# A change to a kernel

A Trainium2 kernel in Tile. Each change is traced through the code before it is run; then its result is given, and at the end why.

## The inputs

From the reference program:

~~~python
D_MODEL = 1024
BATCH = 1
SEQ = 256
DEPTH = 1
N_META = 16
CONV_CH = 512
CONV_KERNEL = 31
RWKV_WIDTH = 512
RWKV_HEAD = 64
RWKV_HEADS = RWKV_WIDTH // RWKV_HEAD
RANK_W = 64
RANK_A = 64
RANK_G = 128
N_BRANCH = 2
SHIFT_TOTAL = 3 * RWKV_WIDTH + RANK_W + RANK_A + RANK_G
IN_SPLITS = [CONV_CH, 2 * CONV_CH, 2 * CONV_CH + SHIFT_TOTAL]
IN_TOTAL = 2 * CONV_CH + SHIFT_TOTAL + N_BRANCH * D_MODEL
RWKV_SPLITS = [RWKV_WIDTH, 2 * RWKV_WIDTH, 3 * RWKV_WIDTH, 3 * RWKV_WIDTH + RANK_W, 3 * RWKV_WIDTH + RANK_W + RANK_A]
PEER_HEADS = 8
PEER_NKEYS = 128
PEER_EXPERTS = PEER_NKEYS * PEER_NKEYS
PEER_DHALF = 128
PEER_TOPK = 16
TOK_BLOCK = 256
RMS_EPS = 1e-6
LN_EPS = 1e-5
GN_EPS = 64e-5
DEPTH_2 = 2
N_MEM = 256
GLA_HEADS = 6
GLA_DK = 64
GLA_DV = 128
GLA_K = GLA_HEADS * GLA_DK
GLA_V = GLA_HEADS * GLA_DV
GLA_GATE_RANK = 16
GLA_TAU = 16.0
GLA_CHUNK = 64
SB_HEADS = 12
SB_DIM = 64
SB_W = SB_HEADS * SB_DIM
SB_BLOCK = 128
MEM_HEADS = 4
MEM_DIM = 64
PEER_KEYS = 128
def setup_inputs(seed=0):
    out = dict(first_inputs(seed))
    for name, value in second_inputs(seed + 1).items():
        if name != "x":
            out[name + "_2"] = value
    return out
def setup_inputs(seed=0):
    import zlib
    import numpy as np
    out = dict(_drawn_inputs(seed))
    spreads = {}
    factors = {'g_mix': 2.885,
     'conv_b': 2.915,
     'conv_ln_g': 3.823,
     'conv_ln_b': 3.883,
     'w_up': 6.371,
     'k_k': 3.321,
     'k_a': 2.985,
     'gn_g': 4.021,
     'gn_b': 4.138,
     'g_final': 4.083,
     'mem_2': 3.422,
     'a_b_gate_2': 4.829,
     'a_head_g_2': 4.441,
     'a_w_mem_kv_2': 3.774,
     'b_w_mem_kv_2': 4.361}
    for name, (base, spread) in spreads.items():
        noise = np.random.default_rng([zlib.crc32(name.encode()), seed]).standard_normal(out[name].shape)
        drawn = base * np.exp(spread * noise) if base else spread * noise
        out[name] = __import__('jax').numpy.asarray(drawn.astype(out[name].dtype))
    for name, factor in factors.items():
        out[name] = (out[name] * factor).astype(out[name].dtype)
    return out
~~~

## The kernel

This version passes the check below. Parts that the changes do not touch are left out, as marked.

~~~python
from contextlib import ExitStack, nullcontext
import concourse.bass as bass
import concourse.tile as tile
from concourse import mybir
F32 = mybir.dt.float32
F32R = mybir.dt.float32r
U32 = mybir.dt.uint32
I32 = mybir.dt.int32
AF = mybir.ActivationFunctionType
OP = mybir.AluOpType
AX = mybir.AxisListType
PSUM = bass.MemoryType.PSUM
TAIL = 3
PACE = 1
RAW, PARTS = 4, 3
FMIN = -3.4028234663852886e38
RMS_EPS, LN_EPS, GN_EPS = 1e-6, 1e-5, 64e-5
def offsets(spec):
    o, n = {}, 0
    for name, w in spec:
        o[name] = slice(n, n + w)
        n += w
    return o, n
VEC1 = [("g_mix", 8), ("g_ffn", 8), ("conv_b", 4), ("conv_ln_g", 4), ("conv_ln_b", 4), ("mu", 14), ("w0", 4),
        ("a0", 4), ("k_k", 4), ("k_a", 4), ("r_k", 4), ("gn_g", 4), ("gn_b", 4), ("conv_w", 124)]
# ... lines 26 to 29 left out
class Net:
    def __init__(self, ctx, nc, tc):
        self.nc, self.tc = nc, tc
        self.cst = ctx.enter_context(tc.tile_pool(name="cst", bufs=1))
        self.sp = ctx.enter_context(tc.tile_pool(name="sp", bufs=PARTS))
        self.xp = ctx.enter_context(tc.tile_pool(name="xp", bufs=1))
        self.ps = ctx.enter_context(tc.tile_pool(name="ps", bufs=2, space=PSUM))
        iota_i = self.sp.tile([128, 128], I32, tag="raw", name="iota_i", bufs=RAW)
# ... lines 38 to 40 left out
        col_i = self.sp.tile([128, 1], I32, tag="raw", name="col_i", bufs=RAW)
        nc.gpsimd.iota(col_i, pattern=[[0, 1]], base=0, channel_multiplier=1)
        self.col = self.cst.tile([128, 1], F32, name="col")
        nc.vector.tensor_copy(self.col, col_i)
        self.ident = self.cst.tile([128, 128], F32, name="ident")
        self.ready = nc.vector.tensor_scalar(self.ident, self.iota, self.col, None, op0=OP.is_equal)
        self.vec2 = self.mark = None
        self.los = []
# ... lines 49 to 55 left out
            self.eps[e] = t
        warm = self.cst.tile([128, 1], F32, name="warm")
        nc.scalar.activation(warm, self.eps[RMS_EPS], AF.Sqrt)
    def stream(self, ap, n=1024):
        nc = self.nc
        raw = self.sp.tile([128, n], F32, tag="raw", name="raw", bufs=RAW)
        nc.sync.dma_start(raw, ap)
        self.chore(self.share)
        hi = self.sp.tile([128, n], F32R, tag="hi", name="hi")
# ... lines 65 to 71 stand in the diff
        while self.due >= 1 and self.chores:
            self.chores.pop(0)()
            self.due -= 1
        self.due = min(self.due, 1.0)
    def clear(self, G):
        assert not self.chores
        v = G.rearrange("(p n) o -> p (n o)", p=128).rearrange("p (i r n) -> p i r n", r=2, n=256)
        z = self.zero[:, None, :].to_broadcast([128, 2, 256])
        for i in range(32):
            self.chores.append(lambda d=v[:, i]: self.nc.sync.dma_start(d, z))
    def behind(self):
        return self.tc.issue_after(self.mark.ins) if self.mark is not None else nullcontext()
    def split(self, hi, lo, src):
        nc = self.nc
        nc.scalar.copy(hi, src)
        nc.vector.tensor_tensor(lo, src, hi.bitcast(F32), op=OP.subtract)
    def mm3(self, out, lh, ll, rh, rl, start, stop):
        mm = self.nc.tensor.matmul
        mm(out, lh, rh, start=start, stop=False)
        mm(out, lh, rl, start=False, stop=False)
        mm(out, ll, rh, start=False, stop=stop)
    def mm8(self, out, hi, lo, xh, xl):
        for i, (l, r) in enumerate(((hi, xh), (hi, xl), (lo, xh))):
# ... lines 95 to 97 left out
    def proj_T(self, wblk, xh, xl, n):
        hi, lo = self.stream(wblk)
        pa = self.ps.tile([128, 512], F32, tag="a", name="pz", bufs=4)
        if self.mark is not None:
            self.mm8(pa[:, :n], hi, lo, xh, xl)
            return pa[:, :n]
        for c in range(8):
            s = slice(c * 128, c * 128 + 128)
            self.mm3(pa[:, :n], hi[:, s], lo[:, s], xh[:, c], xl[:, c], c == 0, c == 7)
        return pa[:, :n]
    def proj_T4(self, wblk, xh, xl):
        hi, lo = self.stream(wblk)
        pa = self.ps.tile([128, 2, 256], F32, tag="a", name="pz4", bufs=4)
        for j in range(2):
            for c in range(4):
                s = slice((j * 4 + c) * 128, (j * 4 + c) * 128 + 128)
                self.mm3(pa[:, j], hi[:, s], lo[:, s], xh[:, c], xl[:, c], c == 0, c == 3)
        return pa
    def proj_nat(self, wrows, xh, xl, order=None):
        order = order or range(wrows.shape[0])
        po = [self.ps.tile([128, 512], F32, tag="y", name="po", bufs=4) for i in range(4)]
        self.acc_nat(po, order, lambda c: (xh[:, c], xl[:, c], *self.stream(wrows[c])))
        return po
    def acc_nat(self, po, order, get):
        mm = self.nc.tensor.matmul
        order = list(order)
        nk = len(order)
        def step(k, q, xh, xl, hi, lo):
            ts = slice((q // 2) * 128, (q // 2) * 128 + 128)
            h = slice((q % 2) * 512, (q % 2) * 512 + 512)
            f, l = k == 0, k == nk - 1
            mm(po[q], xh[:, ts], hi[:, h], start=f, stop=False)
            mm(po[q], xh[:, ts], lo[:, h], start=False, stop=False)
            mm(po[q], xl[:, ts], hi[:, h], start=False, stop=l)
# ... lines 132 to 152 left out
    def to_xT(self, nat, xh, xl, col, diag=None, gvec=None, pool=None, n=128, halves=(0, 1), tag="a", defer=None):
        nc = self.nc
        for half in halves:
            pt = self.ps.tile([128, 4, 128], F32, tag=tag, name="ptr", bufs=4)
            for c in range(4):
                cc = half * 4 + c
                x = nat[:, cc * 128:cc * 128 + 128]
                if diag is None:
                    nc.tensor.transpose(pt[:, c, :n], x, self.ident[:n, :n])
                else:
                    nc.tensor.matmul(pt[:, c, :n], x, diag, start=True, stop=True)
            h = slice(half * 4, half * 4 + 4)
            src = pt[:, :, :n]
            if gvec is not None:
                xf = pool.tile([128, 4, 128], F32, tag="xf", name="xf", bufs=6)
                self.mark = nc.vector.tensor_tensor(xf[:, :, :n], src, gvec[:, h, None].to_broadcast([128, 4, n]),
                                                    op=OP.mult)
                src = xf[:, :, :n]
            hi, lo = xh[:, h, col:col + n], xl[:, h, col:col + n]
            if defer is None:
                self.split(hi, lo, src)
            else:
                nc.scalar.copy(hi, src)
                defer.append(lambda lo=lo, hi=hi, src=src: nc.vector.tensor_tensor(lo, src, hi.bitcast(F32),
                                                                                   op=OP.subtract))
    def bmask(self, pool, tp):
        nc, V = self.nc, self.nc.vector
# ... lines 180 to 183 left out
        V.tensor_scalar(pi, pi, 63, None, op0=OP.bitwise_and)
        x = tp.tile([128, 64], I32, name="xorm")
        V.tensor_tensor(x, ci, pi.to_broadcast([128, 64]), op=OP.bitwise_xor)
# ... lines 187 to 192 left out
        V.tensor_scalar(cm, self.col, 64.0, -64.0, op0=OP.is_ge, op1=OP.mult)
        V.tensor_tensor(cm, cm, self.col, op=OP.add)
        m = {}
        for name, op in (("gt", OP.is_gt), ("ge", OP.is_ge), ("lt", OP.is_lt), ("eq", OP.is_equal)):
            m[name] = pool.tile([128, 64], F32, name="m" + name)
            V.tensor_scalar(m[name], self.iota[:, :64], cm, None, op0=op)
        def new(name, k, val, other):
            m[name] = pool.tile([128, 64], F32, name=name)
            V.scalar_tensor_tensor(m[name], xf[:, k], float(val), other, op0=OP.is_equal, op1=OP.mult)
        for k in range(1, 6):
            new(f"lo{k}", k, 1, m["lt"])
        new("up0", 0, 1, m["gt"])
        m["h64"] = pool.tile([128, 128], F32, name="h64")
        hc = tp.tile([128, 128], F32, name="hc")
        V.tensor_scalar(hc, self.iota, 64.0, None, op0=OP.is_ge)
        V.tensor_scalar(cm, self.col, 64.0, None, op0=OP.is_ge)
        V.tensor_scalar(m["h64"], hc, cm, None, op0=OP.is_equal)
        return m
    def block1(self, a, xh_out, xl_out, stop=None):
        nc, tc = self.nc, self.tc
        V, S, PE = nc.vector, nc.scalar, nc.tensor
        NE = 0.60653065971263342
        with ExitStack() as ctx:
            mp = ctx.enter_context(tc.tile_pool(name="mp", bufs=1))
            vec = mp.tile([128, NV1], F32, name="vec")
# ... lines 218 to 225 stand in the diff
                    n = 16 if tt == 0 else 128
                    xi = st.tile([128, 1024], F32, tag="xi", name="xi", bufs=3)
                    nc.sync.dma_start(xi[:n], a["meta"] if tt == 0 else a["x"][tt * 128 - 128:tt * 128])
                    xs_.append((tt, n, xi))
                    if tt == 1:
                        nc.sync.dma_start(vec, a["vec1"])
                late = []
                for tt, n, xi in xs_:
                    with tc.issue_after(self.ready.ins):
# ... lines 235 to 240 left out
            cd = ctx.enter_context(tc.tile_pool(name="cd", bufs=1))
# ... lines 242 to 244 left out
            V.tensor_scalar(omu, vc("mu"), -1.0, 1.0, op0=OP.mult, op1=OP.add)
            zf = f1.tile([128, 14, 272], F32, name="zf")
            for n, i in enumerate((4, 5, 6, 7, 12, 13, 0, 1, 2, 3, 8, 9, 10, 11)):
# ... lines 248 to 252 left out
                S.copy(z[:, 1:], pz)
                S.activation(zf[:, i], pz, AF.Copy, scale=omu[:, i:i + 1])
                V.scalar_tensor_tensor(zf[:, i], z[:, 0:272], vc("mu", i), zf[:, i], op0=OP.mult, op1=OP.add)
            r_, k_, v_ = zf[:, 0:4], zf[:, 4:8], zf[:, 8:12]
            self.clear(a["G"][0])
            self.share = 2
            with tc.issue_after(self.los[5].ins):
# ... lines 260 to 262 left out
            on = mp.tile([128, 128], F32, name="on")
            nc.gpsimd.memset(on, 1.0 / 512)
            cu = cd.tile([128, 4, 302], F32, name="cu")
            nc.gpsimd.memset(cu[:, :, 0:30], 0.0)
            acc = mp.tile([128, 4, 256], F32, name="acc")
            def gate_proj(i):
                t = mp.tile([128, 256], F32, tag="gt", name="gt", bufs=2)
                S.copy(t, self.proj_T(a["w_in"][22 + i], xh[:, :, 16:], xl[:, :, 16:], 256))
                nc.gpsimd.dma_start(gates[:, i], t)
            def cw(j, i):
                return vec[:, VO1["conv_w"].start + j * 4 + i:VO1["conv_w"].start + j * 4 + i + 1]
            gates = self.dr.tile([128, 16, 256], F32, name="gates")
            def filler():
                for i in range(4):
                    pz = self.proj_T(a["w_in"][4 + i], xh, xl, 272)
                    S.activation(cu[:, i, 30:], pz, AF.Sigmoid)
                    yield
                    pz = self.proj_T(a["w_in"][i], xh, xl, 272)
                    V.tensor_tensor(cu[:, i, 30:], cu[:, i, 30:], pz, op=OP.mult)
                    yield
                for i in range(4):
                    for j in range(31):
                        V.scalar_tensor_tensor(acc[:, i], cu[:, i, 16 + j:272 + j], cw(j, i),
                                               acc[:, i] if j else vc("conv_b", i).to_broadcast([128, 256]),
# ... lines 287 to 328 left out
            hs = mp.tile([128, 4, 8], F32, name="hs")
# ... lines 330 to 334 left out
            pt = self.ps.tile([128, 4, 128], F32, tag="y", name="pt8", bufs=4)
# ... lines 336 to 384 left out
            H = (slice(0, 64), slice(64, 128))
# ... lines 386 to 436 left out
            def yp(nm):
                return self.ps.tile([128, 4, 64], F32, tag="y", name="yp" + nm, bufs=4)
            def prepare(ci):
                nm = f"c{ci}"
                rw = lambda tag, bufs=5: ch.tile([128, 4, 64], F32, tag=tag, name=tag + nm, bufs=bufs)
                D = {}
# ... lines 443 to 447 left out
                    V.tensor_tensor(D[out], pl, bc4(m["gt"]), op=OP.mult)
# ... lines 449 to 454 left out
                A = D["A"]
                W = rw("W")
                V.tensor_tensor(W, A, bc4(m["up0"]), op=OP.mult)
                V.tensor_tensor(W, bc4(m["eq"]), W, op=OP.subtract)
# ... lines 459 to 461 left out
                    tiles(pm, (W, m["eq"]))
# ... lines 463 to 475 left out
                for x in ("bb", "kb", "vv"):
                    pt = yp(nm)
                    tiles(pt, (o[x], m["eq"]))
# ... lines 479 to 482 left out
            def sequence(first, last, st):
                for ci in range(first, last):
                    D = pre[ci]
# ... lines 486 to 498 left out
                    if ci != 4:
                        pt = yp(nm)
# ... lines 501 to 585 left out
    def rows(self, pool, src, tag):
        t = pool.tile([128, 1024], F32, tag=tag, name="row" + tag)
        self.nc.gpsimd.dma_start(t, src.partition_broadcast(128))
        return t
    def load_res(self, pool, h):
        s = []
        for tt in range(2):
# ... lines 593 to 596 left out
    def add_rms(self, pool, s, po, grow, xh, xl, norm=False):
        V = self.nc.vector
        late = []
        for tt in range(2):
            t = s[tt]
            H = [slice(i * 512, i * 512 + 512) for i in range(2)]
            for i in range(2):
                V.tensor_tensor(t[:, H[i]], t[:, H[i]], po[2 * tt + i], op=OP.add)
            r, dg = self.rms_diag(pool, [t[:, h] for h in H], 128)
            tg = pool.tile([128, 1024], F32, tag="tgr", name="tgr", bufs=2)
            for h in H:
                self.mark = V.tensor_tensor(tg[:, h], t[:, h], grow[:, h], op=OP.mult)
            if xh is not None:
                self.to_xT(tg, xh, xl, tt * 128, dg, tag="ay"[tt], defer=late)
            if norm:
                late.append(lambda t=t, tg=tg, r=r: self.nc.gpsimd.tensor_scalar(t, tg, r, None, op0=OP.mult))
        with self.behind():
            for f in late:
                f()
    def add_ln(self, pool, s, po, a, which, xh=None, xl=None, dst=None):
        nc, V = self.nc, self.nc.vector
        l, j = which
        grow = self.rows(pool, a["ln_rows"][(l * 2 + j) * 2], "g")
        brow = self.rows(pool, a["ln_rows"][(l * 2 + j) * 2 + 1], "b")
        H = [slice(i * 512, i * 512 + 512) for i in range(2)]
        late = []
        for tt in range(2):
            t = s[tt]
            st = pool.tile([128, 2, 6], F32, tag="lnst", name="lnst", bufs=2)
            mv = pool.tile([128, 4], F32, tag="lnmv", name="lnmv", bufs=2)
            for i, c in enumerate(H):
                V.scalar_tensor_tensor(t[:, c], t[:, c], ALPHA, po[2 * tt + i], op0=OP.mult, op1=OP.add)
                V.bn_stats(st[:, i], t[:, c])
            V.bn_aggr(mv[:, 0:2], st)
            nc.scalar.activation(mv[:, 2:3], mv[:, 1:2], AF.Sqrt, bias=self.eps[LN_EPS])
            for c in H:
                V.scalar_tensor_tensor(t[:, c], t[:, c], mv[:, 0:1], grow[:, c], op0=OP.subtract, op1=OP.mult)
            V.reciprocal(mv[:, 3:4], mv[:, 2:3])
            for i, c in enumerate(H):
                self.mark = V.scalar_tensor_tensor(t[:, c], t[:, c], mv[:, 3:4], brow[:, c], op0=OP.mult, op1=OP.add)
                if xh is not None:
                    self.to_xT(t, xh, xl, tt * 128, halves=(i,), tag="ay"[tt], defer=late)
                else:
                    nc.sync.dma_start(dst[tt * 128:tt * 128 + 128, c], t[:, c])
            if xh is not None and dst is not None:
                nc.gpsimd.dma_start(dst[tt * 128:tt * 128 + 128], t)
        with self.behind():
            for f in late:
                f()
    def mem_kv(self, mp, a, wk, wv):
        nc, S = self.nc, self.nc.scalar
        mh, ml = (mp.tile([128, 8, 256], F32R, name="mem" + x) for x in "hl")
        for i in range(2):
            raw = self.sp.tile([128, 4, 256], F32, tag="raw", name="memr", bufs=RAW)
# ... lines 651 to 657 left out
        for c4 in range(2):
            hi, lo = self.stream(wv[c4])
# ... lines 660 to 668 left out
    def mem_attention(self, mp, kT, vm, qmT, fh, fl_):
        nc, V, S, PE = self.nc, self.nc.vector, self.nc.scalar, self.nc.tensor
        mT = mp.tile([128, 2, 256], F32, name="moT")
        pT = {(pr, h): mp.tile([128, 2, 256], F32, name=f"mpT{pr}{h}") for pr in range(2) for h in range(2)}
        def finish(pr, h, tt, e):
            ts = slice(tt * 128, tt * 128 + 128)
            pt = self.ps.tile([128, 2, 128], F32, tag="a", name="pmt", bufs=4)
# ... lines 676 to 679 left out
        for pr in range(2):
            for h in range(2):
                H = slice(h * 64, h * 64 + 64)
# ... lines 683 to 699 left out
        for pr in range(2):
            po = self.ps.tile([128, 512], F32, tag="a", name="pmo", bufs=4)
            for h in range(2):
                H = slice(h * 64, h * 64 + 64)
# ... lines 704 to 709 left out
    def proj_v(self, wrows, xh, xl, out, fill):
        po = [self.ps.tile([128, 512], F32, tag="y", name="po", bufs=4) for i in range(4)]
        for c in range(8):
            hi, lo = self.stream(wrows[c], 768)
# ... lines 714 to 722 left out
        for tt in range(2):
            self.nc.scalar.copy(out[:, tt, :512], po[2 * tt])
            self.nc.scalar.copy(out[:, tt, 512:], po[2 * tt + 1][:, :256])
    def mixer_a(self, a, first, xh, xl, xh_out, xl_out, dst):
        nc, tc = self.nc, self.tc
        V, S, PE = nc.vector, nc.scalar, nc.tensor
        v2 = self.vec2
        with tc.tile_pool(name="fa", bufs=1) as fp, tc.tile_pool(name="mm", bufs=1) as mm, \
                tc.tile_pool(name="ma", bufs=1) as mp:
# ... lines 732 to 736 left out
            hi, lo = self.stream(a["a_w_glr"], 128)
# ... lines 738 to 796 left out
            for hd in range(6):
                p, H = hd // 2, slice((hd % 2) * 64, (hd % 2) * 64 + 64)
                pa = self.ps.tile([128, 2, 128], F32, tag="y", name="pat", bufs=4)
# ... lines 800 to 804 left out
            for tt in range(2):
                pt = self.ps.tile([128, 3, 128], F32, tag="y", name="pkt", bufs=4)
# ... lines 807 to 810 left out
            for n in range(3):
                T = slice((n % 2) * 64, (n % 2) * 64 + 64)
                pd = self.ps.tile([128, 3, 128], F32, tag="y", name="pdu", bufs=4)
                for p in range(3):
                    for h in range(2):
                        H = slice(h * 64, h * 64 + 64)
# ... lines 817 to 826 left out
            for hd in range(6):
                p, H = hd // 2, slice((hd % 2) * 64, (hd % 2) * 64 + 64)
# ... lines 829 to 839 left out
            hs, hsT = self.head_select(mp)
# ... lines 841 to 861 left out
    def head_select(self, mp):
        nc = self.nc
        hs = mp.tile([128, 8, 8], F32, name="hs")
# ... lines 865 to 869 left out
    def mixer_b(self, a, first, xh, xl, xh_out, xl_out, dst):
        nc, tc = self.nc, self.tc
        V, S, PE = nc.vector, nc.scalar, nc.tensor
        with tc.tile_pool(name="fb", bufs=1) as fp, tc.tile_pool(name="mm", bufs=1) as mm, \
                tc.tile_pool(name="mb", bufs=1) as mp:
# ... lines 875 to 880 left out
            for i in range(2):
                S.copy(qm[:, i], self.proj_T(W[6 + i], xh, xl, 256))
            gen = self.mem_attention(mm, *kv, qm, fh, fl_)
            fill = lambda: next(gen, None)
# ... lines 885 to 888 left out
            V.tensor_scalar(tri, self.iota, self.col, None, op0=OP.is_le)
            one = mp.tile([128, 128], F32, name="one")
            nc.gpsimd.memset(one, 1.0)
            mk3 = mp.tile([128, 3, 128], F32, name="mk3")
            for i in range(2):
                V.tensor_scalar(mk3[:, i], self.iota, self.col, None, op0=OP.is_gt)
# ... lines 895 to 899 left out
            def softplus(g):
                G = slice(6 * g, 6 * g + 6)
                S.activation(sp[:, G], zz[:, G], AF.Abs)
                S.activation(sp[:, G], sp[:, G], AF.Exp, scale=-1.0)
                S.activation(sp[:, G], sp[:, G], AF.Ln, bias=1.0)
                V.scalar_tensor_tensor(sp[:, G], zz[:, G], 0.0, sp[:, G], op0=OP.max, op1=OP.add)
                for hd in range(6 * g, 6 * g + 6):
                    V.tensor_tensor(d2(sp[:, hd, 0:256]), d2(sp[:, hd, 0:256]), mk3[:, 0:2], op=OP.mult)
            for p in range(6):
                S.activation(q[:, p], self.proj_T(W[p], xh, xl, 256), AF.Copy, scale=0.125)
                fill()
                S.copy(k[:, p], self.proj_T(W[8 + p], xh, xl, 256))
                fill()
                for j in range(2):
                    hd, H = 2 * p + j, slice(j * 64, j * 64 + 64)
                    pz = self.ps.tile([128, 512], F32, tag="y", name="psz", bufs=4)
                    PE.matmul(pz[:, 0:128], k[H, p, 0:128], q[H, p, 0:128], start=True, stop=True)
                    PE.matmul(pz[:, 128:256], k[H, p, 128:256], q[H, p, 128:256], start=True, stop=True)
                    PE.matmul(pz[:, 256:384], k[H, p, 0:128], q[H, p, 128:256], start=True, stop=True)
                    S.copy(zz[:, hd], pz[:, :384])
# ... lines 920 to 922 left out
            for p in range(6):
                po = self.ps.tile([128, 512], F32, tag="y", name="pso", bufs=4)
                for j in range(2):
                    hd, H = 2 * p + j, slice(j * 64, j * 64 + 64)
                    pr = self.ps.tile([128, 512], F32, tag="a", name="psr", bufs=4)
# ... lines 928 to 931 left out
                    V.tensor_tensor(z, z, pr[:, :384], op=OP.subtract)
                    S.activation(z, z, AF.Exp)
                    V.scalar_tensor_tensor(d2(z), d2(z), 1.0, mk3, op0=OP.min, op1=OP.mult)
                    vs = slice(hd * 64, hd * 64 + 64)
                    PE.matmul(po[H, 0:128], v[:, 0, vs], z[:, 0:128], start=True, stop=True)
                    PE.matmul(po[H, 128:256], v[:, 0, vs], z[:, 256:384], start=True, stop=False)
                    PE.matmul(po[H, 128:256], v[:, 1, vs], z[:, 128:256], start=False, stop=True)
                S.copy(o[:, p], po[:, :256])
                if p % 2:
                    Q = slice(p - 1, p + 1)
# ... lines 942 to 948 stand in the diff
        with ExitStack() as ctx:
            cp = ctx.enter_context(tc.tile_pool(name="cp", bufs=1))
            wp = ctx.enter_context(tc.tile_pool(name="wp", bufs=2))
            C = cp.tile([128, 128 * 256], F32, name="C")
            C3 = C.rearrange("p (b t) -> p b t", t=256)
            base = NS * 256
            def scr(n, off):
                return C[:, base + off: base + off + n]
            S = [scr(2048, 2048 * i).rearrange("p (g n) -> p g n", n=128) for i in range(2)]
            tmp = scr(1024, 5120)
            small = [scr(1920, 6144 + 1920 * i) for i in range(2)]
            cand = [scr(512, 512 * i) for i in range(2)]
            eq = scr(4096, 1024)
            views = [self.topk_views(s_) for s_ in small]
            state = {"ub": 0, "tok": 256}
            SYNC = mybir.DependencyInfo(mybir.DependencyClass.Sync, mybir.DependencyReason.DATA)
            last = []
# ... lines 966 to 1005 stand in the diff
                    B = wp.tile([128, 4, 128], F32, tag="B", name="B")
                    pg = self.ps.tile([128, 4, 128], F32, tag="y", name="pg", bufs=4)
                    V.tensor_tensor(B, self.iota[:, None, :].to_broadcast([128, 4, 128]),
                                    idT[:, 1, t1:t1 + 4, None].to_broadcast([128, 4, 128]), op=OP.is_equal)
                    for j in range(4):
                        t = t1 + j
                        i1, gg = idT[:, 0, t:t + 1], idT[:, 2, t:t + 1]
                        if j < dve_a:
                            V.tensor_scalar(A[:, j], self.iota, i1, gg, op0=OP.is_equal, op1=OP.mult)
                        else:
                            nc.scalar.activation(A[:, j], self.iota, AF.Abs, bias=idT[:, 3, t:t + 1])
                            nc.scalar.activation(A[:, j], A[:, j], AF.Relu, scale=idT[:, 4, t:t + 1], bias=gg)
                        nc.tensor.matmul(pg[:, j], B[:, j], A[:, j], start=True, stop=True)
                    pT = pg.rearrange("p t b -> p b t")
                    n = state["ub"]
                    if n < 128:
                        nc.scalar.copy(C3[:, n:, t0:t0 + 4], pT[:, n:])
# ... lines 1023 to 1039 stand in the diff
                nc.sync.dma_start(raw, skT[i])
                sk.append(raw)
            def score(g, qT):
                pg = self.ps.tile([128, 2, 128], F32, tag="y", name="pscore", bufs=4)
                for tt in range(2):
                    nc.tensor.matmul(pg[:, tt], qT[:, tt * 128:tt * 128 + 128],
                                     sk[g // 8][:, (g % 8) * 128:(g % 8) * 128 + 128], start=True, stop=True)
                for tt in range(2):
                    nc.scalar.copy(S[tt][:, g], pg[:, tt])
            for g in range(16):
                hi, lo = self.stream(wq[g])
                if g == PARTS:
                    self.mark = None
                pa = self.ps.tile([128, 512], F32, tag="a", name="pq", bufs=4)
                if g < 2:
                    self.mm8(pa[:, :256], hi, lo, xh, xl)
                else:
                    for c in range(8):
                        s = slice(c * 128, c * 128 + 128)
                        self.mm3(pa[:, :256], hi[:, s], lo[:, s], xh[:, c], xl[:, c], c == 0, c == 7)
                if g:
                    score(g - 1, qT)
# ... lines 1062 to 1068 stand in the diff
            if Gnext is not None:
                self.clear(Gnext)
                self.share = 0.25
            for b in range(128):
# ... lines 1073 to 1086 stand in the diff
            py = [self.ps.tile([128, 512], F32, tag="y", name="py", bufs=4) for i in range(4)]
            Gv = G.rearrange("(p b t) o -> p b (t o)", p=128, t=128)
            gate = [None]
            def vstep(b):
                if b % 4 == 0:
                    gate[0] = wp.tile([128, 4, 128], F32, tag="A", name="gate")
                    after(nc.gpsimd.dma_start(gate[0], Gv[:, b:b + 4]))
                hi, lo = self.stream(v[b])
                with tc.issue_after(self.los[-1].ins):
                    V.tensor_tensor(C3[:, b, :128], C3[:, b, :128], gate[0][:, b % 4], op=OP.mult)
                ch = wp.tile([128, 256], F32R, tag="ch", name="ch", bufs=TAIL)
                cl = wp.tile([128, 256], F32R, tag="cl", name="cl", bufs=TAIL)
                self.split(ch, cl, C3[:, b])
                return ch, cl, hi, lo
            self.acc_nat(py, range(128), vstep)
        return py
    def topk_views(self, s):
# ... lines 1104 to 1115 stand in the diff
        V.max(v[:, 0:8], src)
        V.max_index(i[:, 0:8], v[:, 0:8], src)
        V.match_replace(r, v[:, 0:8], src, FMIN)
        V.max(v[:, 8:16], r)
        V.max_index(i[:, 8:16], v[:, 8:16], r)
    def topk1(self, w, S, tmp, i):
# ... lines 1122 to 1149 stand in the diff
        V.tensor_scalar(cu[:, 1], bif, 2, None, op0=OP.logical_shift_right)
        V.tensor_copy(cf, cu)
        a, b = cf[:, 0], cf[:, 1]
# ... lines 1153 to 1184 stand in the diff
def blk4(w):
    d, n = w.shape
    return w.reshape(4, 128, n // 256, 2, 128).transpose(2, 1, 3, 0, 4).reshape(n // 256, 128, 1024)
def cols(v):
    return v.reshape(-1, 128).T
def prep(I):
    import numpy as np
    g = lambda n: np.asarray(I[n])
    src = {"g_mix": g("g_mix")[0], "g_ffn": g("g_ffn")[0], "conv_b": g("conv_b")[0], "conv_ln_g": g("conv_ln_g")[0],
           "conv_ln_b": g("conv_ln_b")[0], "mu": g("mu_shift")[0], "w0": g("w0")[0], "a0": g("a0")[0],
           "k_k": g("k_k")[0], "k_a": g("k_a")[0], "r_k": g("r_k")[0].reshape(-1), "gn_g": g("gn_g")[0],
           "gn_b": g("gn_b")[0], "conv_w": g("conv_w")[0].reshape(-1)}
    A = {}
    A["vec1"] = np.concatenate([cols(src[n]) for n, _ in VEC1], axis=1)
    A["x"] = g("x")[0]
    A["meta"] = g("meta_tokens")
    A["w_in"] = blk(g("w_in")[0])
    A["wa_up"] = np.concatenate([g("w_up")[0], g("a_up")[0]], axis=0)
    A["g_up"] = g("g_up")[0]
    A["w_conv_out"] = blk4(g("w_conv_out")[0])
    A["w_rwkv_out"] = blk4(g("w_rwkv_out")[0])
    A["w_o"] = g("w_o")[0].reshape(8, 128, 1024)
    rows = np.concatenate([np.stack([g("ln_g_2"), g("ln_b_2")], axis=2).reshape(8, 1024)], axis=0)
    A["ln_rows"] = rows
    A["g_final_row"] = g("g_final")
    A["g_ffn_row"] = g("g_ffn")[0]
    src = {"b_gate": g("a_b_gate_2")[0], "head_g": g("a_head_g_2")[0].reshape(-1)}
    for l in range(2):
        for j in range(2):
            src[f"ln{l}{j}g"], src[f"ln{l}{j}b"] = g("ln_g_2")[l, j], g("ln_b_2")[l, j]
    A["vec2"] = np.concatenate([cols(src[n]) for n, _ in VEC2], axis=1)
    A["memT"] = g("mem_2")[0].T.reshape(8, 128, 256).transpose(1, 0, 2)
    w = g("a_w_in_2")[0]
    A["a_w_inT"] = blk(np.concatenate([w[:, :768], w[:, 1536:2304], w[:, 2320:2576]], axis=1))
    A["a_w_glr"] = w[:, 2304:2320].reshape(8, 128, 16).transpose(1, 0, 2).reshape(128, 128)
    A["a_w_v"] = w[:, 768:1536].reshape(8, 128, 768)
    A["a_w_gate2"] = g("a_w_gate2_2")[0]
    A["a_w_out"] = g("a_w_out_2")[0].reshape(8, 128, 1024)
    kv = g("sb_w_kv_2")
    A["b_wT"] = blk(np.concatenate([g("b_w_in_2")[0], kv[:, :768]], axis=1))
    A["b_w_v"] = kv[:, 768:].reshape(8, 128, 768)
    A["b_w_out"] = g("b_w_out_2")[0].reshape(8, 128, 1024)
    for n in "ab":
        w = g(n + "_w_mem_kv_2")[0]
        A[n + "_w_mk"] = blk(w[:, :256])
        A[n + "_w_mv"] = w[:, 256:].reshape(2, 4, 128, 256).transpose(0, 2, 1, 3).reshape(2, 128, 1024)
    def peer_in(l, wq, sk, u, v):
        A[f"wq{l}"] = blk(wq)
        A[f"sk{l}"] = sk.reshape(2, 8, 128, 128).transpose(0, 3, 1, 2).reshape(2, 128, 1024)
        A[f"u{l}"] = u.reshape(128, 128, 8, 128).transpose(0, 3, 2, 1).reshape(128, 128, 1024)
        A[f"v{l}"] = v.reshape(128, 128, 1024)
# ... lines 1236 to 1238 left out
            peer_in(l + 1, g("peer_w_q_2")[l], g("peer_subkeys_2")[l], g("peer_u_2")[l], g("peer_v_2")[l])
    return {k: np.ascontiguousarray(v) for k, v in A.items()}
def build(nc, tc, a):
    with ExitStack() as ctx:
        n = Net(ctx, nc, tc)
        n.vec2 = n.cst.tile([128, NV2], F32, name="vec2")
        dr = ctx.enter_context(tc.tile_pool(name="dr", bufs=1, space=bass.MemoryType.DRAM))
        n.dr = dr
        hs = [dr.tile([256, 1024], F32, name=f"h{i}") for i in range(3)]
# ... lines 1248 to 1274 stand in the diff
def kernel(**inputs):
    import concourse.bacc as _bacc
    from concourse.bass_utils import run_bass_kernel_spmd as _run
    nc = _bacc.Bacc("TRN2", target_bir_lowering=False, num_devices=1)
    arrays, aps = {}, {}
    for name, v in prep(inputs).items():
        arrays[f"in_{name}_dram"] = v
        aps[name] = nc.dram_tensor(f"in_{name}_dram", v.shape, mybir.dt.from_np(v.dtype), kind="ExternalInput").ap()
    out = nc.dram_tensor("out_0_dram", (256, 1024), F32, kind="ExternalOutput").ap()
# ... lines 1284 to 1288 left out
~~~

## The check

Each version is built for the chip and then run in the instruction-level simulator with its race detector on. The run must end, and the outputs must be finite and agree with the reference within bounds. A version can fail by a data race, a semaphore race, a deadlock, NaN or inf, wrong values, a read of memory that it has not written, or a refusal by the build. The simulator fills memory that was never written with NaN and refuses most reads of bytes that still belong to an earlier tile. Tile gives a tile its slot at its first write; tiles of one tag take their slots in the order in which the code first writes them, while other ready work may be reordered; a deadlock over slots is found when the kernel is built. The race detector takes semaphore waits and drains, with what follows from them, as order. Queue order serves between TensorE's matmuls and transposes, except in the row-tile case below; on another engine it does not order a compute instruction's write after an earlier compute instruction's read, whatever the distance. It also counts as data races, when nothing orders them, two engines on one PSUM bank and 32-partition quadrant, reads included; two matmuls from different row tiles of one tiling mode into one bank and quadrant; and two Pool instructions in which different Q7 cores both read or both write the same 16 partitions, the cores being counted from each operand's start partition. A wait on an engine's compute instruction covers its earlier compute instructions. Most reads of SBUF or PSUM bytes last written under another tensor's name are refused, padding included.

## Change 1, to the kernel above

~~~diff
--- before.py
+++ after.py
@@ -65,7 +65,10 @@
         lo = self.sp.tile([128, n], F32R, tag="lo", name="lo")
         nc.scalar.copy(hi, raw)
         with self.behind():
-            self.los.append(nc.vector.tensor_tensor(lo, raw, hi.bitcast(F32), op=OP.subtract))
+            for i in range(0, n, 512):
+                p = slice(i, min(i + 512, n))
+                sub = nc.vector.tensor_tensor(lo[:, p], raw[:, p], hi[:, p].bitcast(F32), op=OP.subtract)
+            self.los.append(sub)
         return hi, lo
     def chore(self, n):
         self.due += n
@@ -218,8 +221,8 @@
             def vc(name, i=None):
                 s = VO1[name]
                 return vec[:, s] if i is None else vec[:, s.start + i:s.start + i + 1]
-            xh = self.xp.tile([128, 8, 272], F32R, tag="xh", name="xh1")
-            xl = self.xp.tile([128, 8, 272], F32R, tag="xl", name="xl1")
+            xx = self.xp.tile([128, 8, 2, 272], F32R, tag="x", name="x1")
+            xh, xl = xx[:, :, 0], xx[:, :, 1]
             with tc.tile_pool(name="st", bufs=1) as st:
                 xs_ = []
                 for tt in (1, 2, 0):
@@ -942,7 +945,7 @@
                     self.split(fh[:, Q], fl_[:, Q], o[:, Q])
             po = self.proj_nat(a["b_w_out"], fh, fl_, (6, 7, 0, 1, 2, 3, 4, 5))
             self.add_ln(fp, res, po, a, (1, 0), xh_out, xl_out, dst)
-    def peer(self, xh, xl, wq, skT, uT, v, G, Gnext=None, rate=1.5, dve_a=2):
+    def peer(self, xh, xl, xx, wq, skT, uT, v, G, Gnext=None, rate=1.5, dve_a=2):
         nc, tc = self.nc, self.tc
         V = nc.vector
         NS = 88
@@ -966,40 +969,7 @@
             def after(i):
                 for j in last:
                     tc.add_manual_dep(i.ins, j.ins.name, SYNC, reason="adds of the head before")
-            def background():
-                for g in range(16):
-                    for tt in range(2):
-                        yield from self.topk1(views[tt], S[tt], tmp, 2 * g + tt)
-                yield from self.topk2(views[0], cand[0], tmp, eq)
-                pick = views[0]["pick"]
-                idx = wp.tile([128, 128], U32, tag="idx", name="idx", bufs=1)
-                gts = wp.tile([128, 128], F32, tag="gts", name="gts", bufs=1)
-                V.tensor_copy(gts, pick[:, 2])
-                V.tensor_scalar(pick[:, 0], pick[:, 0], 128.0, self.col, op0=OP.mult, op1=OP.add)
-                V.scalar_tensor_tensor(pick[:, 0], pick[:, 1], 16384.0, pick[:, 0], op0=OP.mult, op1=OP.add)
-                V.tensor_copy(idx, pick[:, 0])
-                for h in range(8):
-                    now = []
-                    for k in range(16 * h, 16 * h + 16):
-                        i = nc.gpsimd.indirect_dma_start(
-                            G, bass.IndirectOffsetOnAxis(ap=idx[:, k:k + 1], axis=0), gts[:, k:k + 1], None,
-                            compute_op=OP.add)
-                        for j in now:
-                            tc.declare_no_dep(i.ins, j.ins, reason="distinct experts of a head")
-                        after(i)
-                        now.append(i)
-                    last[:] = now
-                yield 0.8
-                yield from self.topk2(views[1], cand[1], tmp, eq)
-                pick = views[1]["pick"]
-                pt = self.ps.tile([128, 512], F32, tag="y", name="pt", bufs=4)
-                for i in range(3):
-                    nc.tensor.transpose(pt[:, i * 128:i * 128 + 128], pick[:, i], self.ident)
-                idT = wp.tile([128, 5, 128], F32, tag="idT", name="idT", bufs=1)
-                nc.scalar.copy(idT[:, 0:3].rearrange("p a b -> p (a b)"), pt[:, :384])
-                V.tensor_scalar(idT[:, 3], idT[:, 0], -1.0, None, op0=OP.mult)
-                V.tensor_scalar(idT[:, 4], idT[:, 2], -1.0, None, op0=OP.mult)
-                yield 1.0
+            def gates():
                 for t0 in range(252, 127, -4):
                     t1 = t0 - 128
                     A = wp.tile([128, 4, 128], F32, tag="A", name="A")
@@ -1023,17 +993,61 @@
                     V.tensor_tensor(C3[:, :n, t0:t0 + 4], C3[:, :n, t0:t0 + 4], pT[:, :n], op=OP.mult)
                     state["tok"] = t0
                     yield 0.6 + 0.26 * dve_a + 0.06 + 0.00416 * n
-            bg = background()
+            idx = wp.tile([128, 128], U32, tag="idx", name="idx", bufs=1)
+            gts = wp.tile([128, 128], F32, tag="gts", name="gts", bufs=1)
+            idT = wp.tile([128, 5, 128], F32, tag="idT", name="idT", bufs=1)
+            def scatter(hf):
+                K = slice(64 * hf, 64 * hf + 64)
+                pick = views[0]["pick"]
+                V.tensor_copy(gts[:, K], pick[:, 2, K])
+                V.tensor_scalar(pick[:, 0, K], pick[:, 0, K], 128.0, self.col, op0=OP.mult, op1=OP.add)
+                V.scalar_tensor_tensor(pick[:, 0, K], pick[:, 1, K], 16384.0, pick[:, 0, K], op0=OP.mult, op1=OP.add)
+                V.tensor_copy(idx[:, K], pick[:, 0, K])
+                for h in range(4 * hf, 4 * hf + 4):
+                    now = []
+                    for k in range(16 * h, 16 * h + 16):
+                        i = nc.gpsimd.indirect_dma_start(
+                            G, bass.IndirectOffsetOnAxis(ap=idx[:, k:k + 1], axis=0), gts[:, k:k + 1], None,
+                            compute_op=OP.add)
+                        for j in now:
+                            tc.declare_no_dep(i.ins, j.ins, reason="distinct experts of a head")
+                        after(i)
+                        now.append(i)
+                    last[:] = now
+                yield 0.7
+            def spread():
+                pick = views[1]["pick"]
+                pt = self.ps.tile([128, 512], F32, tag="y", name="pt", bufs=4)
+                for i in range(3):
+                    nc.tensor.transpose(pt[:, i * 128:i * 128 + 128], pick[:, i], self.ident)
+                nc.scalar.copy(idT[:, 0:3].rearrange("p a b -> p (a b)"), pt[:, :384])
+                V.tensor_scalar(idT[:, 3], idT[:, 0], -1.0, None, op0=OP.mult)
+                V.tensor_scalar(idT[:, 4], idT[:, 2], -1.0, None, op0=OP.mult)
+                yield 1.0
+                yield from gates()
+            jobs = [[], []]
+            for tt in range(2):
+                for hf in range(2):
+                    for g in range(8 * hf, 8 * hf + 8):
+                        jobs[tt].append((g + 1, self.topk1(views[tt], S[tt], tmp, 2 * g + tt)))
+                    jobs[tt].append((8 * hf + 8, self.topk2(views[tt], cand[tt], tmp, eq, 4 * hf)))
+                    if tt == 0:
+                        jobs[tt].append((8 * hf + 8, scatter(hf)))
+            jobs[1].append((16, spread()))
             debt = [0.0]
-            def pull(budget):
+            def pull(budget, scored=16):
                 debt[0] += budget
                 with tc.issue_after(self.los[-PACE].ins):
                     while debt[0] > 0:
-                        c = next(bg, None)
+                        q = next((q for q in jobs if q and q[0][0] <= scored), None)
+                        if q is None:
+                            debt[0] = 0.0
+                            return
+                        c = next(q[0][1], None)
                         if c is None:
-                            return False
-                        debt[0] -= c
-                return True
+                            q.pop(0)
+                        else:
+                            debt[0] -= c
             sk = []
             for i in range(2):
                 raw = self.sp.tile([128, 1024], F32, tag="raw", name="skr", bufs=RAW)
@@ -1062,7 +1076,7 @@
                 qT = wp.tile([128, 256], F32, tag="act", name="qT")
                 nc.scalar.copy(qT, pa[:, :256])
                 if g > 1:
-                    pull(rate)
+                    pull(rate, g - 1)
             score(15, qT)
             while self.chores:
                 self.chore(1)
@@ -1073,14 +1087,27 @@
                 pull(rate)
                 hi, lo = self.stream(uT[b])
                 pa = self.ps.tile([128, 512], F32, tag="a", name="pu", bufs=4)
-                for c in range(8):
-                    s = slice(c * 128, c * 128 + 128)
-                    self.mm3(pa[:, :256], hi[:, s], lo[:, s], xh[:, c], xl[:, c], c == 0, c == 7)
+                src = pa
+                if any(jobs):
+                    for c in range(8):
+                        s = slice(c * 128, c * 128 + 128)
+                        self.mm3(pa[:, :256], hi[:, s], lo[:, s], xh[:, c], xl[:, c], c == 0, c == 7)
+                else:
+                    for c in range(8):
+                        s = slice(c * 128, c * 128 + 128)
+                        nc.tensor.matmul(pa, hi[:, s], xx[:, c].rearrange("p x n -> p (x n)"), start=c == 0, stop=False)
+                    for c in range(8):
+                        s = slice(c * 128, c * 128 + 128)
+                        nc.tensor.matmul(pa[:, 256:], lo[:, s], xh[:, c], start=False, stop=c == 7)
+                    src = wp.tile([128, 256], F32, tag="A", name="sum")
+                    nc.scalar.copy(src, pa[:, 256:])
+                    with tc.issue_after(self.los[-1].ins):
+                        V.tensor_tensor(src, src, pa[:, :256], op=OP.add)
                 tm = state["tok"]
-                nc.scalar.activation(C3[:, b, :tm], pa[:, :tm], AF.Gelu)
+                nc.scalar.activation(C3[:, b, :tm], src[:, :tm], AF.Gelu)
                 if tm < 256:
                     act = wp.tile([128, 256], F32, tag="act", name="act")
-                    nc.scalar.activation(act[:, tm:], pa[:, tm:256], AF.Gelu)
+                    nc.scalar.activation(act[:, tm:], src[:, tm:256], AF.Gelu)
                     V.tensor_tensor(C3[:, b, tm:], C3[:, b, tm:], act[:, tm:], op=OP.mult)
                 state["ub"] = b + 1
             pull(1e9)
@@ -1104,12 +1131,12 @@
         return {
             "tv": s[:, 0:256].rearrange("p (g j) -> p g j", j=16),
             "ti": s[:, 256:512].bitcast(U32).rearrange("p (g j) -> p g j", j=16),
-            "tif": s[:, 512:768].rearrange("p (c h j) -> p c h j", c=2, j=16),
+            "tif": s[:, 512:768].rearrange("p (f c h j) -> p f c h j", f=2, c=2, j=16),
             "bv": s[:, 768:896].rearrange("p (h k) -> p h k", k=16),
             "bi": s[:, 896:1024].bitcast(U32).rearrange("p (h k) -> p h k", k=16),
             "pick": s[:, 1024:1408].rearrange("p (a n) -> p a n", a=3),
-            "cu": s[:, 1408:1664].bitcast(U32).rearrange("p (c n) -> p c n", c=2),
-            "cf": s[:, 1664:1920].rearrange("p (c n) -> p c n", c=2),
+            "cu": s[:, 1408:1664].bitcast(U32).rearrange("p (f c n) -> p f c n", f=2, c=2),
+            "cf": s[:, 1664:1920].rearrange("p (f c n) -> p f c n", f=2, c=2),
         }
     def top16(self, v, i, src, r):
         V = self.nc.vector
@@ -1122,28 +1149,30 @@
         g = i // 2
         self.top16(w["tv"][:, g], w["ti"][:, g], S[:, g], tmp[:, (i % 8) * 128:(i % 8) * 128 + 128])
         yield 1.0
-    def topk2(self, w, cand, tmp, eq):
+    def topk2(self, w, cand, tmp, eq, h0):
         nc = self.nc
         V = nc.vector
-        tv, ti, tif, bv, bi = w["tv"], w["ti"], w["tif"], w["bv"], w["bi"]
-        pick, cu, cf = w["pick"], w["cu"], w["cf"]
+        H, N = slice(h0, h0 + 4), slice(16 * h0, 16 * h0 + 64)
+        bv, bi, pick = w["bv"][:, H], w["bi"][:, H], w["pick"][:, :, N]
+        tif, cu, cf = (w[x][:, h0 // 4] for x in ("tif", "cu", "cf"))
+        tv4 = w["tv"].rearrange("p (h c) j -> p h c j", c=2)[:, H]
+        ti4 = w["ti"].rearrange("p (h c) j -> p h c j", c=2)[:, H]
         for c in range(2):
-            V.tensor_copy(tif[:, c], ti.rearrange("p (h c) j -> p h c j", c=2)[:, :, c])
-        tv4 = tv.rearrange("p (h c) j -> p h c j", c=2)
-        c3 = cand.rearrange("p (h n) -> p h n", h=8)
+            V.tensor_copy(tif[:, c], ti4[:, :, c])
+        c3 = cand[:, :256].rearrange("p (h n) -> p h n", h=4)
         for a0, a1, nb, o in ((0, 1, 16, 0), (1, 4, 8, 16), (4, 8, 4, 40), (8, 16, 1, 56)):
             n = a1 - a0
             V.tensor_tensor(c3[:, :, o:o + n * nb].rearrange("p h (a b) -> p h a b", b=nb),
-                            tv4[:, :, 0, a0:a1, None].to_broadcast([128, 8, n, nb]),
-                            tv4[:, :, 1, None, 0:nb].to_broadcast([128, 8, n, nb]), op=OP.add)
-        yield 1.2
-        for h in range(8):
+                            tv4[:, :, 0, a0:a1, None].to_broadcast([128, 4, n, nb]),
+                            tv4[:, :, 1, None, 0:nb].to_broadcast([128, 4, n, nb]), op=OP.add)
+        yield 0.9
+        for h in range(4):
             self.top16(bv[:, h], bi[:, h], c3[:, h], tmp[:, h * 64:h * 64 + 64])
             yield 0.7
         gt = pick[:, 2].rearrange("p (h k) -> p h k", k=16)
-        V.tensor_tensor(gt, bv, bv[:, :, 0:1].to_broadcast([128, 8, 16]), op=OP.subtract)
+        V.tensor_tensor(gt, bv, bv[:, :, 0:1].to_broadcast([128, 4, 16]), op=OP.subtract)
         nc.scalar.activation(pick[:, 2], pick[:, 2], AF.Exp)
-        pf, t, u = (tmp[:, 512 + 128 * i:640 + 128 * i] for i in range(3))
+        pf, t, u = (tmp[:, 512 + 64 * i:576 + 64 * i] for i in range(3))
         bif = bi.rearrange("p h k -> p (h k)")
         V.tensor_copy(pf, bif)
         V.tensor_scalar(cu[:, 0], bif, 3, None, op0=OP.logical_shift_right)
@@ -1153,32 +1182,33 @@
         V.tensor_scalar(t, a, -1.0, 0.0, op0=OP.add, op1=OP.max)
         V.scalar_tensor_tensor(t, b, -6.0, t, op0=OP.add, op1=OP.max)
         V.scalar_tensor_tensor(a, pf, -48.0, t, op0=OP.add, op1=OP.max)
-        yield 1.5
+        yield 1.2
         V.tensor_scalar(t, a, 8.0, 8.0, op0=OP.mult, op1=OP.add)
         V.scalar_tensor_tensor(t, a, 16.0, t, op0=OP.mult, op1=OP.min)
         V.tensor_scalar(u, a, 4.0, 24.0, op0=OP.mult, op1=OP.add)
         V.scalar_tensor_tensor(u, a, 48.0, u, op0=OP.add, op1=OP.min)
         V.tensor_tensor(t, t, u, op=OP.min)
         V.tensor_tensor(b, pf, t, op=OP.subtract)
-        yield 1.1
-        r16 = lambda t: t.rearrange("p (n k) -> p n k", k=16)
-        e2 = eq.rearrange("p (j n) -> p j n", j=16)
+        yield 0.9
+        e = eq[:, :2048].rearrange("p (j n k) -> p j n k", j=16, k=16)
+        cfn = cf.rearrange("p c n -> p (c n)").rearrange("p (n k) -> p n k", k=16)
         tj = tif.rearrange("p c h j -> p (c h) j")
         for j in range(16):
-            V.scalar_tensor_tensor(r16(e2[:, j]), r16(cf.rearrange("p c n -> p (c n)")), float(j),
-                                   tj[:, :, j, None].to_broadcast([128, 16, 16]), op0=OP.is_equal, op1=OP.mult)
+            V.scalar_tensor_tensor(e[:, j], cfn, float(j), tj[:, :, j, None].to_broadcast([128, 8, 16]),
+                                   op0=OP.is_equal, op1=OP.mult)
             if j % 4 == 3:
-                yield 1.3
-        e3 = eq.rearrange("p (j n) -> p n j", j=16)
-        for i in range(4):
-            N = slice(i * 64, i * 64 + 64)
-            V.tensor_reduce(pick[:, 0:2].rearrange("p c n -> p (c n)")[:, N], e3[:, N], axis=AX.X, op=OP.add)
-            yield 1.1
-        sm = t[:, 0:8]
+                yield 1.1
+        for n in (1024, 512, 256):
+            V.tensor_tensor(eq[:, :n], eq[:, :n], eq[:, n:2 * n], op=OP.add)
+            if n > 256:
+                yield 0.0012 * n
+        V.tensor_tensor(pick[:, 0:2], eq[:, 0:128].rearrange("p (c n) -> p c n", c=2),
+                        eq[:, 128:256].rearrange("p (c n) -> p c n", c=2), op=OP.add)
+        sm = t[:, 0:4]
         V.tensor_reduce(sm, gt, axis=AX.X, op=OP.add)
         V.reciprocal(sm, sm)
-        V.tensor_tensor(gt, gt, sm[:, :, None].to_broadcast([128, 8, 16]), op=OP.mult)
-        yield 0.5
+        V.tensor_tensor(gt, gt, sm[:, :, None].to_broadcast([128, 4, 16]), op=OP.mult)
+        yield 1.2
 def blk(w):
     d, n = w.shape
     return w.reshape(d // 128, 128, n // 128, 128).transpose(2, 1, 0, 3).reshape(n // 128, 128, d)
@@ -1248,27 +1278,28 @@
         a["h1"] = hs[0]
         a["G"] = [dr.tile([128 * 128 * 128, 1], F32, name=f"G{l}") for l in range(3)]
         def xt():
-            return [n.xp.tile([128, 8, 256], F32R, tag="x" + x, name="x" + x) for x in "hl"]
+            t = n.xp.tile([128, 8, 2, 256], F32R, tag="x", name="x")
+            return t[:, :, 0], t[:, :, 1], t
         def peer(l, x):
             return n.peer(*x, a[f"wq{l}"], a[f"sk{l}"], a[f"u{l}"], a[f"v{l}"], a["G"][l],
                           a["G"][l + 1] if l < 2 else None)
         x = xt()
-        n.block1(a, *x)
+        n.block1(a, *x[:2])
         nc.gpsimd.dma_start(n.vec2, a["vec2"])
         py = peer(0, x)
         x, y = xt(), xt()
         def first_a(fp):
             s = n.load_res(fp, hs[0])
-            n.add_rms(fp, s, py, n.rows(fp, a["g_final_row"], "g"), *x, norm=True)
+            n.add_rms(fp, s, py, n.rows(fp, a["g_final_row"], "g"), *x[:2], norm=True)
             return s
-        n.mixer_a(a, first_a, *x, *y, hs[1])
+        n.mixer_a(a, first_a, *x[:2], *y[:2], hs[1])
         py = peer(1, y)
         x, y = xt(), xt()
         def first_b(fp):
             s = n.load_res(fp, hs[1])
-            n.add_ln(fp, s, py, a, (0, 1), *x)
+            n.add_ln(fp, s, py, a, (0, 1), *x[:2])
             return s
-        n.mixer_b(a, first_b, *x, *y, hs[2])
+        n.mixer_b(a, first_b, *x[:2], *y[:2], hs[2])
         py = peer(2, y)
         with tc.tile_pool(name="fc", bufs=1) as fp:
             n.add_ln(fp, n.load_res(fp, hs[2]), py, a, (1, 1), dst=a["out"])
~~~

### Trace

**Step 1. The hunks in order.**
- `stream`: the subtract into `lo` is cut into pieces of 512 columns; `los` gets the last piece.
- `block1` and `xt`: tags `xh`/`xl` become one tag `x`, shaped [128,8,2,n], with views for high and low.
- `peer`: gains an `xx` argument. `background` is split into `scatter`, `spread`, `gates` and two queues `jobs`; `idx`, `gts`, `idT` are created early in `wp`.
- `pull`: gains `scored` and picks from two queues that share `tmp` and `eq`.
- u loop: once the jobs are gone, 512-wide matmuls into bank `pa`, then a ScalarE copy and a VectorE add in a tag `A` tile.
- `topk_views`: `tif`, `cu`, `cf` are split by half.
- `topk2`: works on four heads, on `cand[:, :256]` and `eq[:, :2048]`, with fold adds in place of the reduces.
- `build`: passes `x[:2]` or the full triple.

**Step 2. stream.** For n=1024 the pieces are 0:512 and 512:1024; for 768 they are 0:512 and 512:768; for 128 there is one piece, 0:128. Every byte of `lo` is written before the matmuls that Tile makes wait on it. The loop always binds `sub` before `self.los.append(sub)`. Nothing is left over.

**Step 3. The merged x tile.** In bytes per partition, 8·2·272·4 = 17408, equal to twice 8·272·4. Can one slot of tag `x` stall? `x1` is written first, then block1's output; later x is written by `first_a`/`first_b` and y by the final `add_ln`. By then the printed reads of x are earlier in the code, so the release precedes y's first write. The view `xx[:, :, 0]` keeps partitions in dim 0 and a unit inner step. Some readers of `xh` lie in left-out lines; the printed ones accept the view.

**Step 4. The wide matmuls.** `xx[:, c].rearrange("p x n -> p (x n)")` merges [2,256] with strides 256 and 1, so it is 512 contiguous columns, one bank of fp32 output. The c=0 matmul has `start` and covers the whole bank. Columns 0:256 collect hi·xh; columns 256:512 collect hi·xl, then lo·xh. The sum of the halves is the old three-term product. No matmul with `stop` writes the first 256 columns, but the Trainium skill's PSUM page states that `last_mm` has no observable effect on hardware. Do two engines read the bank at once? ScalarE reads it in `nc.scalar.copy(src, pa[:, 256:])`, and the VectorE add reads `src`, so it waits for that copy. The next user of the bank waits for both. With no jobs left, `tok` is 128, and both `src[:, :128]` and `src[:, 128:256]` are written.

**Step 5. Shapes in topk2.** `e` is 16·8·16 = 2048 columns, each j a block of 128. Folds of 1024, 512 and 256 leave two blocks, and the last add writes `pick[:, 0:2]` as [128,2,64]. `tif` per half is 2·4·16 = 128 columns, and `cu`/`cf` per half 2·64. `pf`, `t`, `u` take tmp 512:704. All agree.

**Step 6. Where the scratch lies.** `scr` offsets are unchanged: `S[0]` is 0:2048, `S[1]` is 2048:4096, 128 columns per group. `cand[0]` is 0:512, `cand[1]` is 512:1024, and `eq = scr(4096, 1024)` starts at 1024. So `eq[:, :2048]` is 1024:3072, which is `S[0]` groups 8 to 15 and `S[1]` groups 0 to 7. The old `background` finished all 32 `topk1` calls before `topk2`, so S was dead. Now the first-half `topk2` stands before `topk1` of groups 8 to 15 in `jobs[0]`. Are those scores live when `eq` is written?

**Step 7. The queue by hand, rate 1.5.** The call is `pull(rate, g - 1)` from g=2.
- g=2: scored 1. jobs[0] group 0 leaves 0.5, jobs[1] group 0 leaves −0.5.
- g=3: debt 1.0, jobs[0] group 1, leaving 0.
- The pattern repeats in pairs: g=4 does group 2 and jobs[1] group 1; g=8 does group 6 and jobs[1] group 3; g=9 does jobs[0] group 7, leaving 0.
- g=10: scored 9, debt 1.5. jobs[0]'s head is `topk2` with key 8. It yields 0.9, then 0.7, leaving −0.1.
- g=11: 1.4, two heads, leaving 0.
- g=12: 1.5, the last head 0.7, then 1.2, leaving −0.4.
- g=13: 1.1, the 0.9 step leaves 0.2, then j=0 to 3 write `eq` 0:512, that is scr 1024:1536.

Before the pull at g=13, `score(12, qT)` has run, so `S[0]` groups 8 to 11 hold real scores. No `topk1` of them has run; they stand behind this `topk2` and `scatter(0)`. The writes of `e[:, j]` overwrite them with is_equal products.

**Step 8. How far it spreads.** At g=14 and g=15 further j blocks are written, and the last ones, in the first pull of the u loop, cover scr up to 3072, including `S[1]` groups 4 to 7 at 2560:3072. jobs[1] has only taken groups 0 to 3, and jobs[0] is preferred while its head is eligible, so those groups are lost as well. The cands fare better: `cand[0]` covers groups 0 and 1 and `cand[1]` groups 4 and 5 of `S[0]`, all consumed by then.

**Step 9. Does anything restore or catch it?** `score(g)` writes each group once. `C` is one tile in one name, so Tile orders the overwrite after the score copy and `topk1` after the overwrite: no race and no foreign-tile read. The replaced bytes are small integers or zeros, all written. `top16` then gives finite values and positions within 128; Exp sees differences from the maximum, so nothing overflows. The experts and gates of heads 4 to 7, and of heads 2 and 3 for the second token tile, are simply wrong.

**Step 10. Remaining places.** Does `tmp` suffer from queue switching? A jobs[1] `topk2` could only be interrupted when jobs[0] becomes eligible again; jobs[0] is still in its own `topk2` throughout the g loop, and later `scored` is 16 so jobs[0] drains first. That closes. `gates` overwrites the scratch only after both queues' top-k work, since `spread` has key 16 and is last. With many tied zeros, repeated positions within a head would matter to the `declare_no_dep` scatters; the Trainium skill does not say how ties resolve, so this stays a small possibility for a race.

**Step 11. Weighing.** The overwrite of unread scores follows from the printed offsets and Python-time order, so it holds on every schedule and in all three peer calls. The likely first failure is a finite mismatch with the reference; a race from duplicate experts is only possible.

Verdict before the run: it gives wrong values (chance of passing: 3 in 100).

### Result

The version failed with a data race.

~~~text
RaceCondition: Single-core race (core 0)
READ(G0_93) without proper synchronization with prior op WRITE(G0_93) that updates DMASW4_49 to 48, but this READ only waited on DMASW4_49 >= 32. Both are SDMA packets (numbered per (queue, engine) ring, over the whole run, in the order their producers registered them): prior is packet #20 on SWDGE queue 0 (qPoolDynamic) engine 5; current is packet #21 on SWDGE queue 0 (qPoolDynamic) engine 5: same ring (engine 5), but no packet from #20 up to (not including) #21 carries DMB, and a bit on the later packet itself orders nothing before it. Remedy: DMB on the earlier packet (or one between them)  [cut]
Prior Instruction I-4754 :  PL DMACopy wait:S[DVE_49]>=641 out=[dt.float32@G0_93_set:[[1, 2097152], [1, 1]]] in=[dt.float32@gts_3927_set:[[128, 128], [1, 1]], dt.uint32@idx_3926_set:[[128, 128], [1, 1]], R[Pool_last_index_4752]] queue=qPoolDynamic mode=Copy oob_is_err=True cce_op=AluOpType.add single_packet=False ant_dge_precooked=False  update:S[DMASW4_49]+=16
Current Instruction I-4757 :  PL DMACopy wait:S[DMASW5_49]>=32 out=[dt.float32@G0_93_set:[[1, 2097152], [1, 1]]] in=[dt.float32@gts_3927_set+1:[[128, 128], [1, 1]], dt.uint32@idx_3926_set+1:[[128, 128], [1, 1]], R[Pool_last_index_4755]] queue=qPoolDynamic mode=Copy oob_is_err=True cce_op=AluOpType.add single_packet=False ant_dge_precooked=False  update:S[DMASW5_49]+=16
~~~

## Trying a fix

The message reports a read of `G0_93` by I-4757 (`gts` column 1) unordered after the write of I-4754 (column 0), which raises DMASW4_49 to 48. Both belong to head 0, whose scatters `declare_no_dep` assumes distinct. Step 6 found `eq` over `S[0]` groups 8 to 15, but head 0 suffers in the other direction. The pull at g=14 writes j=4 to 7 into `eq` 512:1024, groups 12 to 15. Then `score(14)` and `score(15)` overwrite `eq` 768:1024, blocks 6 and 7, before the folds. Raw scores enter `pick`, so experts likely repeat. The halved `jobs` order set this off. `eq` needs 2048 columns outside both S; only 1024 plus 256 are free there. Blocks 80 to 87 of `C` supply them, unused until the u loop arrives.

~~~diff
--- before.py
+++ after.py
@@ -949,5 +949,5 @@
         nc, tc = self.nc, self.tc
         V = nc.vector
-        NS = 88
+        NS = 80
         with ExitStack() as ctx:
             cp = ctx.enter_context(tc.tile_pool(name="cp", bufs=1))
@@ -962,5 +962,5 @@
             small = [scr(1920, 6144 + 1920 * i) for i in range(2)]
             cand = [scr(512, 512 * i) for i in range(2)]
-            eq = scr(4096, 1024)
+            eq = scr(2048, 10240)
             views = [self.topk_views(s_) for s_ in small]
             state = {"ub": 0, "tok": 256}
~~~

The scratch becomes 48·256 = 12288 columns, and `eq` fills 10240:12288, clear of scores, `tmp` and `small`; `C` does not grow. Top-k work through `spread` costs about 87.4, of which the g loop pulls 21, so it ends near b=45, before block 80. `cand` covers consumed groups only. The wide matmuls and fold sums may still hide a fault, since the race ended the run early, but their shapes agree. Chance of passing: 85 in 100.

The patched version passed the check.

The pass confirms that the overlap of `eq` with the scores caused the race; the patched version was not run on a chip. It cures the fault in both directions and adds no order. "Blocks 80 to 87 of `C` supply them" holds for the space gained: `eq` itself lies in blocks 120 to 127, since all scratch moves down. Top-k must now end before b=80, not 88. `cand` still lies over `S[0]` and relies on queue order.

## Why change 1 failed

The deciding rule comes from the code: `reason="distinct experts of a head"` is true only while `pick` holds real top-k positions. The Trainium skill's page "DMA: Bandwidth & Descriptors" supplies the other half: even on one ring, a read after an earlier write is unordered.

Before the change, `background` took all 32 `topk1` steps first, each costing 1.0, and the g loop pulls 21, so `topk2` began after `score(15, qT)`.

A chip would be harmed: the indices are wrong, and that page says overlapping accumulates lose additions.

The trace in hindsight. Step 9 went wrong. Its words "`score(g)` writes each group once" are true, but it followed only `eq` overwriting scores, never later scores overwriting `eq`. So its list of wrong heads leaves out heads 0 to 3 of the first token tile. Its "small integers or zeros" fails for groups 8 to 11, 14 and 15, where the folds leave sums that contain raw scores. Step 7 had already placed `topk2` between score calls. Carrying it to `score(14, qT)`, group 14 at 14·128 = 1792 against `e[:, 6]` at 1024+768 = 1792, would have shown the damage to heads 0 to 3.

Step 9's "no race" covered only Tile's tracked accesses and left out `declare_no_dep`. Step 10 met it but tied it to tied zeros and called it small. Step 11 then ranked wrong values first, although the race check meets the scatters before the output comparison.

The second fault, unread scores overwritten by `eq` in steps 6 to 8, is real by the offsets. The patched version does not have it, since `eq` there lies past both score regions. The pull arithmetic of step 7 recounts correctly.

To carry over. When a change starts a stage earlier over aliased scratch, check both directions of overwriting between it and its still-running producer. Then check whether the values feed a `declare_no_dep` whose stated reason depends on them.
